# A change to a kernel

A Trainium2 kernel in raw Bass. Each change is traced through the code before it is run; then its result is given, and at the end why.

## The inputs

From the reference program:

~~~python
D_MODEL = 1024
BATCH = 1
SEQ = 256
DEPTH = 1
DEC_BATCH = 8
DEC_SEQ = 1
PAST_LEN = 2048
PAGE_SIZE = 128
GDN_HEADS = 4
GDN_DK = 128
GDN_DV = 128
CONV_WIDTH = 4
GDN_CHUNK = 64
MLA_HEADS = 4
MLA_NOPE = 128
MLA_ROPE = 64
MLA_V = 128
MLA_Q_RANK = 384
MLA_KV_RANK = 256
ROPE_THETA = 10000.0
Q_BLOCK = 128
MLA_SCALE = (MLA_NOPE + MLA_ROPE) ** -0.5
MEM_TOKENS = 256
X_HEADS = 4
X_HEAD_DIM = D_MODEL // X_HEADS
N_EXPERTS = 32
TOP_K = 4
D_FF = D_MODEL
SWIGLU_LIMIT = 7.0
SWIGLU_ALPHA = 1.702
NORM_EPS = 1e-6
GDN_QK_W = GDN_HEADS * GDN_DK
GDN_V_W = GDN_HEADS * GDN_DV
CONV_CH = 2 * GDN_QK_W + GDN_V_W
MLA_OUT_W = MLA_HEADS * MLA_V
MIX_WIDTH = GDN_V_W + MLA_OUT_W
IN_SPLITS = (CONV_CH, GDN_V_W, GDN_HEADS, GDN_HEADS, MLA_Q_RANK, MLA_KV_RANK, MLA_ROPE)
IN_COLS = CONV_CH + GDN_V_W + 2 * GDN_HEADS + MLA_Q_RANK + MLA_KV_RANK + MLA_ROPE
kernel_name = 'hybrid_gdn_mla_xmem_moe_step'
~~~

The reference program's inputs, by name, type and shape:

~~~text
x_prompt: float32 [1, 256, 1024]
x_sample: float32 [8, 1, 1024]
state_gdn: float32 [1, 8, 4, 128, 128]
state_conv: float32 [1, 8, 3, 1536]
cache_latent: float32 [160, 1, 128, 256]
cache_krope: float32 [160, 1, 128, 64]
page_table: int32 [8, 16]
cache_mem_k: float32 [1, 8, 256, 4, 256]
cache_mem_v: float32 [1, 8, 256, 4, 256]
mem_prompt: float32 [1, 256, 1024]
norm_mix: float32 [1, 1024]
w_in: float32 [1, 1024, 2760]
conv_w: float32 [1, 4, 1536]
a_log: float32 [1, 4]
dt_bias: float32 [1, 4]
gdn_norm: float32 [1, 128]
q_norm: float32 [1, 384]
w_uq: float32 [1, 384, 4, 192]
kv_norm: float32 [1, 256]
w_uk: float32 [1, 256, 4, 128]
w_uv: float32 [1, 256, 4, 128]
w_out: float32 [1, 1024, 1024]
norm_x: float32 [1, 1024]
mem_norm: float32 [1, 1024]
w_xq: float32 [1, 1024, 1024]
w_xk: float32 [1, 1024, 1024]
w_xv: float32 [1, 1024, 1024]
w_xo: float32 [1, 1024, 1024]
norm_ffn: float32 [1, 1024]
w_router: float32 [1, 1024, 32]
b_router: float32 [1, 32]
w_e1: float32 [1, 32, 1024, 2048]
b_e1: float32 [1, 32, 2048]
w_e2: float32 [1, 32, 1024, 1024]
b_e2: float32 [1, 32, 1024]
norm_final: float32 [1024]
~~~

## The kernel

This version passes the check below. Parts that the changes do not touch are left out, as marked.

~~~python
import numpy as np
import concourse.bass as bass
from concourse import mybir
F32 = mybir.dt.float32
BF16 = mybir.dt.bfloat16
I32 = mybir.dt.int32
ALU = mybir.AluOpType
ACT = mybir.ActivationFunctionType
AX = mybir.AxisListType.X
P = 128
D = 1024
KD = D // P
SEQ, DEC = 256, 8
TOK = SEQ + DEC
NT = 3
ROWS = (P, P, DEC)
H = 4
# ... lines 18 to 24 left out
QR, KVR, ROPE, NOPE = 384, 256, 64, 128
QK = NOPE + ROPE
PAST, PAGE = 2048, 128
NPAGE = PAST // PAGE
MLA_SCALE = QK ** -0.5
XD = 256
MEM = 256
NE, TOPK = 32, 4
SLOTS = 64
EPS = 1e-6
NEG = -1e30
LEVELS = 6
C_ID, C_ONE, C_TRI, C_BLK, C_LVL = 0, 128, 256, 384, 512
# ... lines 38 to 48 left out
ARENA = 45680
CACHED = (PAST // P) * (KVR + ROPE)
AT_WIN, AT_HEADS, AT_HIST = 0, 22528, 44032
V_CONV, V_MIX, V_MEM, V_X, V_FFN, V_Q, V_GDN, V_ALL = 0, 48, 56, 64, 72, 80, 83, 84
# ... lines 53 to 69 left out
    half = ROPE // 2
    freq = (1.0 / (np.float32(10000.0) ** (np.arange(half, dtype=np.float32) / np.float32(half)))).astype(np.float32)
    for t in range(NT):
        pos = (t * P + r if t < 2 else np.full(P, PAST)).astype(np.float32)
# ... lines 74 to 79 left out
    sel = np.repeat(np.tile(np.eye(NE, dtype=np.float32), (3, 1)), SLOTS, axis=1)
# ... lines 81 to 83 left out
        self.sem, self.n = sem, 0
    def link(self, eng, ins):
        self.n += 1
        ins.then_inc(self.sem, 1)
        eng.wait_ge(self.sem, self.n)
class Arena:
    def __init__(self, tensor, at):
        self.tensor, self.at = tensor, at
    def take(self, shape, dt=F32):
# ... lines 93 to 106 left out
def cols(t):
    return slice(t * P, t * P + ROWS[t])
def build(nc, x_prompt, x_sample, state_gdn, state_conv, cache_latent, cache_krope, page_table,
# ... lines 110 to 115 left out
    def sem(name, lasting=False):
        s = nc.alloc_semaphore(name)
        if not lasting:
            recent.append(s)
        return s
# ... lines 121 to 128 left out
    res = keep("res", [P, NT, D])
    xnT = keep("xnT", [P, KD, TOK])
    arena = keep("arena", [P, ARENA])
    small = keep("small", [P, 64])
    ps = nc.alloc_psum_tensor("ps", [P, 8, 512], F32)
    def c_(at, n=P, rows=P):
        return cst[0:rows, at:at + n]
    ident = c_(C_ID)
    dve_chain, act_chain, pool_chain = (Chain(sem(n, True)) for n in ("dve_steps", "act_steps", "pool_steps"))
# ... lines 138 to 148 left out
    def norm_steps(tag, src, tiles, gain_at, ready, ready_at, at, dst=None, kept=None, banks=range(8)):
        squared, varied, rooted, scaled = (sem(f"{tag}_{n}") for n in ("squared", "varied", "rooted", "scaled"))
        turned, emptied = sem(f"{tag}_turned"), sem(f"{tag}_emptied")
        place_of = Arena(arena, at)
        junk = place_of.take([P, D])
# ... lines 154 to 169 left out
        def scale(dve, i):
            t, place = tiles[i], i % 2 if kept is None else i
            if i >= 2 and kept is None:
                dve.wait_ge(turned, 2 * (i - 1))
            nc.vector.tensor_scalar(xs[0:ROWS[t], place, :], src[0:ROWS[t], t, :], small[0:ROWS[t], 8 + t:9 + t], None, ALU.mult).then_inc(scaled, 1)
# ... lines 175 to 184 left out
        def take_out(dve, i):
            r = ROWS[tiles[i]]
            for j in range(2):
                dve.wait_ge(turned, 2 * i + j + 1)
                nc.vector.tensor_tensor(dst[:, 4 * j:4 * j + 4, cols(tiles[i])],
                                        ps[:, banks[(2 * i + j) % nb], :].rearrange("p (k n) -> p k n", k=4)[:, :, 0:r],
                                        rep(vec[:, gain_at + 4 * j:gain_at + 4 * j + 4], [P, 4, r]), ALU.mult).then_inc(emptied, 1)
        return squares, factors, scale, turn, take_out
    def normed_transposed(tag, src, tiles, *rest_of, **named):
        squares, factors, scale, turn, take_out = norm_steps(tag, src, tiles, *rest_of, **named)
        with nc.Block() as block:
            @block.scalar
            def _(act):
                squares(act)
# ... lines 199 to 207 left out
            def _(pe):
                for i in range(len(tiles)):
                    turn(pe, i)
    with nc.Block() as block:
        squares, factors, scale, turn, take_out = norm_steps("mix", res, (0, 1, 2), V_MIX, x_loaded, 32, AT_HEADS, banks=range(6))
# ... lines 213 to 232 left out
        def _(pe):
            pe.wait_ge(const_loaded, 16)
            pe.wait_ge(vec_loaded, 7 * 16)
            pe.transpose(ps[:, 7, 0:V_ALL], vrow[:, :], c_(C_ID, V_ALL, V_ALL)).then_inc(vec_turned, 1)
            for i in range(NT):
                turn(pe, i)
# ... lines 239 to 265 left out
    S = keepers.take([P, H, P])
# ... lines 267 to 428 left out
        half = ROPE // 2
# ... lines 430 to 440 left out
    for _ in range(2):
# ... lines 442 to 468 left out
        def _(pool):
            pool.wait_ge(ml["idx"], 1)
            for b in range(2):
                load_sequence(pool, b)
# ... lines 473 to 513 left out
                nc.vector.tensor_copy(krT[0:ROPE, cols(t)], ps[0:ROPE, 2 * t + 1, 2 * P:2 * P + r]).then_inc(ml["moved"], 1)
# ... lines 515 to 633 left out
                nc.vector.tensor_scalar(sc[:, h, P:384], sc[:, h, P:384], total[:, 1:2], None, ALU.mult).then_inc(ap["probs"], 1)
            for h in range(H):
                dve.wait_ge(ap["turned"], h + 1)
                nc.vector.tensor_copy(pT[:, h, :], ps[:, h, 0:384]).then_inc(ap["pt_ready"], 1)
# ... lines 638 to 665 left out
        def _(sp):
            sp.dma_start(alog[:, :], a_log[0].partition_broadcast(P)).then_inc(decay_loaded, 16)
            sp.dma_start(dtb[:, :], dt_bias[0].partition_broadcast(P)).then_inc(decay_loaded, 16)
            sp.wait_ge(g1["rows_made"], 1)
            sp.dma_start(st[:, :, :], state_gdn[0].rearrange("b h k v -> k (b h) v")).then_inc(state_loaded, 16)
        @block.gpsimd
        def _(pool):
            load_sequence(pool, 2)
# ... lines 674 to 948 left out
        def _(pool):
            for k in range(STEP_SCAN):
                sampled_pool(pool, k)
# ... lines 952 to 986 left out
        def _(act):
            for k in range(STEP_SCAN, STEP_HEAD):
                sampled_act(act, k)
        @block.gpsimd
        def _(pool):
            for k in range(STEP_SCAN, STEP_HEAD):
                sampled_pool(pool, k)
# ... lines 994 to 1046 left out
    AT_WK, AT_MEMT, AT_MV, AT_WOUT, AT_WV, AT_WXQ, AT_WXO = 0, 8192, 10240, 12288, 20480, 28672, 36864
    AT_QX, AT_MKT = AT_WOUT + 3 * D, AT_WOUT + 3 * D + KD * TOK
    weight = lambda at: Arena(arena, at).take([P, KD, D])
    wk, wv, wout, wxq, wxo = (weight(at) for at in (AT_WK, AT_WV, AT_WOUT, AT_WXQ, AT_WXO))
    memt = Arena(arena, AT_MEMT).take([P, 2, D])
    mem_loaded, wkv_loaded, wout_loaded, wxq_loaded, wxo_loaded = (
        sem(n, True) for n in ("mem_loaded", "wkv_loaded", "wout_loaded", "wxq_loaded", "wxo_loaded"))
# ... lines 1054 to 1058 left out
        link = lambda ins: dve_chain.link(dve, ins)
# ... lines 1060 to 1072 left out
        def _(sp):
            load_w_out(sp, 0)
            store(sp, gdn_prompt[0, 0].rearrange("h k v -> k h v"), S[:, :, :])
            sp.wait_ge(sm["updated"], H)
            store(sp, gdn_sample[0].rearrange("b h k v -> k (b h) v"), st[:, :, :])
        @block.scalar
        def _(act):
            nc.scalar.activation(sig01, rest[:, 0:2, Z0:Z0 + H * P], ACT.Sigmoid).then_inc(gn["sig"], 1)
            for k in range(STEP_HEAD, STEP_REST):
                sampled_act(act, k)
        @block.gpsimd
        def _(pool):
            for k in range(STEP_HEAD, STEP_REST):
                sampled_pool(pool, k)
# ... lines 1087 to 1151 left out
        def _(sp):
            load_w_out(sp, 1)
            sp.wait_ge(sa["pv_done"], DEC)
            sp.dma_start(memt, mem_prompt[0].rearrange("(t p) d -> p t d", p=P)).then_inc(mem_loaded, 16)
            sp.dma_start(wk, w_xk[0].rearrange("(k p) n -> p k n", p=P)).then_inc(wkv_loaded, 16)
        @block.gpsimd
        def _(pool):
            for k in range(STEP_REST, STEPS):
                sampled_pool(pool, k)
        @block.scalar
        def _(act):
            nc.scalar.activation(sig, rest[:, 2:3, Z0:Z0 + H * P], ACT.Sigmoid).then_inc(gn["sig"], 1)
            act.wait_ge(gn["var"], 1)
            nc.scalar.activation(gw[:, 1, :], gw[:, 1, :], ACT.Sqrt).then_inc(gn["root"], 1)
            for k in range(STEP_REST, STEPS):
                sampled_act(act, k)
# ... lines 1168 to 1198 left out
    part = place.take([DEC, 4, H])
# ... lines 1200 to 1228 left out
        nc.scalar.activation(part, part, ACT.Exp, scale=MLA_SCALE)
        nc.scalar.activation(own, own, ACT.Exp, scale=MLA_SCALE).then_inc(jn["exp"], 1)
    def join_weights(dve):
        link = lambda ins: dve_chain.link(dve, ins)
# ... lines 1233 to 1261 left out
    def add_projection(tag, src, w, loaded, at, sync, vector, tensor=no_more, scalar=no_more):
        made = sem(f"{tag}_made")
        with nc.Block() as block:
            @block.sync
            def _(sp):
                sync(sp)
            @block.scalar
            def _(act):
                scalar(act)
# ... lines 1271 to 1310 left out
    squares, factors, scale, turn, take_out = norm_steps("mem", memt, (0, 1), V_MEM, mem_loaded, 16, AT_WXO + KD * MEM, dst=memT, banks=(5, 6))
# ... lines 1312 to 1337 left out
    qxT = Arena(arena, AT_QX).take([P, KD, TOK])
    oxT = xnT
    G = 4
    Kx = Arena(arena, AT_WK).take([P, G, 2, D])
    Vx = Arena(arena, AT_WV).take([P, G, 2, D])
    kx_loaded = [sem(f"xkey{b}_loaded") for b in range(G)]
    vx_loaded = sem("xvalue_loaded")
    squares, factors, scale, turn, take_out = norm_steps("x", res, (0, 1, 2), V_X, x_loaded, 64, AT_WOUT, banks=(6, 7))
# ... lines 1346 to 1380 left out
        def _(act):
            squares(act)
# ... lines 1383 to 1403 left out
    def fill(sp, n, e):
        s, x = n % RING, n % 2
        if n < 16:
            k = n // 2
            src = w_e1[0, bass.ds(e + x, 1), k * P:(k + 1) * P, :].rearrange("a p n -> (a p) n")
            sp.dma_start(ring[s], src).then_inc(full[s], 16)
        else:
            k = 2 * ((n - 16) // 2)
            src = w_e2[0, bass.ds(e + x, 1), k * P:(k + 2) * P, :].rearrange("a (k p) n -> p (a k) n", p=P)
            sp.dma_start(ring[s].rearrange("p (k n) -> p k n", k=2), src).then_inc(full[s], 16)
    after_wxq = Arena(arena, AT_WXQ)
    scx = after_wxq.take([P, 8, MEM])
    pTx = after_wxq.take([P, H, 2, SEQ])
    X_SCALE = XD ** -0.5
    cx = {n: sem("cross_" + n) for n in ("q_made", "q_moved", "scored", "max", "exp", "probs", "turned", "pt_ready", "out", "out_moved")}
    with nc.Block() as block:
        @block.sync
        def _(sp):
            sp.dma_start(wxo, w_xo[0].rearrange("(k p) n -> p k n", p=P)).then_inc(wxo_loaded, 16)
            for n in range(2):
                fill(sp, n, 0)
        @block.tensor
        def _(pe):
            pe.wait_ge(wxq_loaded, 16)
            for c in range(KD):
                if c >= 4:
# ... lines 1430 to 1453 left out
        def _(act):
# ... lines 1455 to 1458 left out
            for h in range(H):
                act.wait_ge(cx["max"], h + 1)
                for i in (2 * h, 2 * h + 1):
                    last = nc.scalar.activation(scx[:, i, :], ps[:, 4 + h, (i % 2) * MEM:(i % 2 + 1) * MEM], ACT.Exp,
                                                bias=small[:, 30 + i:31 + i], scale=X_SCALE, accum_out=small[:, 38 + i:39 + i])
                last.then_inc(cx["exp"], 1)
        @block.vector
        def _(dve):
# ... lines 1467 to 1473 left out
            for h in range(H):
# ... lines 1475 to 1479 left out
                nc.vector.tensor_tensor(scx[:, 2 * h:2 * h + 2, :], scx[:, 2 * h:2 * h + 2, :], rep(total, [P, 2, MEM]), ALU.mult).then_inc(cx["probs"], 1)
            for h in range(H):
                dve.wait_ge(cx["turned"], h + 1)
                nc.vector.tensor_copy(pTx[:, h, :, :].rearrange("p s n -> p (s n)"), ps[:, h, :]).then_inc(cx["pt_ready"], 1)
# ... lines 1484 to 1598 stand in the diff
    sel = early_moe.take([P, NT, NE])
    gate = early_moe.take([P, NT, NE])
    slot = early_moe.take([P, NT, MAXR * NE + 2])
    cnt = early_moe.take([P, 16])
# ... lines 1603 to 1627 stand in the diff
    glu = late_moe.take([P, D])
    lin = late_moe.take([P, D])
    sg = late_moe.take([P, D])
    aT = late_moe.take([P, KD, P])
# ... lines 1632 to 1640 stand in the diff
    lp = {n: sem("pair_" + n) for n in ("picked", "gated", "gathered", "xe_ready", "gt_turned", "gt_ready", "glu", "clipped", "joined", "sig", "act", "a_turned",
                                        "a_act", "a_dve", "y_act", "y_dve", "combined", "added")}
# ... lines 1643 to 1650 left out
    def last_pair(eng):
        return eng.value_load(rounds[0:1, 1:2], min_val=PAIRS - 1, max_val=MAXR * PAIRS - 1)
# ... lines 1653 to 1665 stand in the diff
            with sp.Fori(0, nr * PAIRS - 1) as it:
                e = sp.snap((it % PAIRS) * 2)
# ... lines 1668 to 1679 left out
        def _(pe):
# ... lines 1681 to 1735 left out
            def combine(it):
                pe.wait_ge(lp["y_act"], it + 1)
                pe.wait_ge(lp["y_dve"], it + 1)
                for t in range(2):
                    for c in range(2):
                        pe.matmul(ps[:, COMBINE_BANKS[2 * t + c], :], gT[:, t, :], ye[:, c * 512:(c + 1) * 512],
                                  start=True, stop=True).then_inc(lp["combined"], 1)
                pe.wait_ge(lp["added"], it * ADDS + (ADDS + 1))
                for j in range(4):
# ... lines 1745 to 1758 stand in the diff
                    last = pe.matmul(ps[0:ROWS[t], bank, 0:NE], xT[:, k, cols(t)], wr[:, k, :], start=(k == 0), stop=(k == KD - 1))
                if KD - 1 in steps:
                    last.then_inc(mo["logits"], 1)
            def positions(t, bank, before):
                r = ROWS[t]
# ... lines 1764 to 1809 stand in the diff
            pe.wait_ge(mo["pick_loaded"], 16)
            pe.wait_ge(mo["bias_ready"], 1)
# ... lines 1812 to 1835 left out
        def _(act):
            def pair(it):
# ... lines 1838 to 1841 left out
                nc.scalar.activation(sg[:, :], glu[:, :], ACT.Sigmoid, scale=1.702).then_inc(lp["sig"], 1)
                act.wait_ge(lp["a_turned"], it + 1)
                nc.scalar.copy(aT[:, 0:4, :].rearrange("p k n -> p (k n)"), ps[:, 6, :]).then_inc(lp["a_act"], 1)
                wait_y(act, it)
                nc.scalar.copy(ye[:, 0:512], ps[:, 4, :]).then_inc(lp["y_act"], 1)
# ... lines 1847 to 1890 stand in the diff
            act.wait_ge(mo["squared"], 1)
            root(1)
            for half in range(2):
                act.wait_ge(mo["scaled"], 3 + half)
# ... lines 1895 to 1911 left out
        @block.gpsimd
# ... lines 1913 to 1929 stand in the diff
                for half in range(2):
                    pool.wait_ge(mo["part"], 5 + 2 * i + half)
                    take_off(1, x_part(1, i), 512 * half, 512 * (half + 1))
# ... lines 1933 to 1943 stand in the diff
                link(nc.vector.reciprocal(stat[0:ROWS[t], 9 + t:10 + t], stat[0:ROWS[t], 6 + t:7 + t]))
            def choose(t, bank):
                r = ROWS[t]
                link(nc.vector.scalar_tensor_tensor(LG[0:r, t, 0:NE], ps[0:r, bank, 0:NE], stat[0:r, 9 + t:10 + t], br[0:r, :], ALU.mult, ALU.add))
# ... lines 1948 to 1951 left out
                nc.vector.tensor_tensor(sel[0:r, t, :], LR[0:r, t, 0:NE], LG[0:r, t, 0:NE], ALU.not_equal).then_inc(mo["sel"], 1)
            def place_in(t, bank):
# ... lines 1954 to 1960 left out
            def first_picks(t):
                for x in range(2):
                    q = ROWS[t] if t < 2 else QROWS
                    last = nc.vector.tensor_scalar(picked[0:q, t, 64 * x:64 * x + 64], c_(C_IOTA, SLOTS, q), slot[0:q, t, x:x + 1], None, ALU.is_equal)
                return last
            def first_gates():
                for x in range(2):
                    for t in range(NT):
                        q = ROWS[t] if t < 2 else QROWS
# ... lines 1970 to 2039 stand in the diff
            link(nc.vector.tensor_scalar(cnt[:, 6:7], cnt[:, 7:8], float(NE // 2), -1.0, ALU.mult, ALU.add))
            nc.vector.tensor_copy(rounds[:, 0:1], cnt[:, 7:8])
            nc.vector.tensor_copy(rounds[:, 1:2], cnt[:, 6:7]).then_inc(mo["rounds"], 1)
# ... lines 2043 to 2065 left out
                nc.vector.scalar_tensor_tensor(lin[:, :], lin[:, :], 1.0, glu[:, :], ALU.add, ALU.mult).then_inc(lp["joined"], 1)
# ... lines 2067 to 2107 left out
    with nc.Block() as block:
        place = Arena(arena, AT_MOE)
        nf, junk = place.take([P, D]), place.take([P, D])
# ... lines 2111 to 2121 left out
        def _(act):
            for t in range(NT):
                act_chain.link(act, nc.scalar.activation(junk[0:ROWS[t], :], res[0:ROWS[t], t, :], ACT.Square, accum_out=small[0:ROWS[t], t:t + 1]))
            nc.scalar.copy(small[:, 3:4], small[:, 3:4]).then_inc(fn["sq"], 1)
            act.wait_ge(fn["var"], 1)
            nc.scalar.activation(small[:, 4:7], small[:, 4:7], ACT.Sqrt).then_inc(fn["root"], 1)
# ... lines 2128 to 2156 left out
~~~

## The check

Each version is built for the chip and then run in the instruction-level simulator with its race detector on. The run must end, and the outputs must be finite and agree with the reference within bounds. A version can fail by a data race, a semaphore race, a deadlock, NaN or inf, wrong values, a read of memory that it has not written, or a refusal by the build. The simulator fills memory that was never written with NaN and refuses most reads of bytes that still belong to an earlier tile. The race detector takes semaphore waits and drains, with what follows from them, as order. Queue order serves between TensorE's matmuls and transposes, except in the row-tile case below; on another engine it does not order a compute instruction's write after an earlier compute instruction's read, whatever the distance. It also counts as data races, when nothing orders them, two engines on one PSUM bank and 32-partition quadrant, reads included; two matmuls from different row tiles of one tiling mode into one bank and quadrant; and two Pool instructions in which different Q7 cores both read or both write the same 16 partitions, the cores being counted from each operand's start partition. A wait on an engine's compute instruction covers its earlier compute instructions. Most reads of SBUF or PSUM bytes last written under another tensor's name are refused, padding included.

## Change 1, to the kernel above

~~~diff
--- before.py
+++ after.py
@@ -1484,115 +1484,20 @@
             for k in range(KD):
                 dve.wait_ge(cx["out"], k + 1)
                 nc.vector.tensor_copy(oxT[:, k, 0:SEQ], ps[:, 4 + k % 4, 0:SEQ]).then_inc(cx["out_moved"], 1)
-    after_wxq = Arena(arena, AT_WXQ)
-    KTx = after_wxq.take([P, 2, KD, MEM])
-    qpad = after_wxq.take([P, KD, DEC, 32])
-    pS = after_wxq.take([P, MEM])
-    pST = after_wxq.take([P, 2, P])
-    oS = after_wxq.take([P, D])
-    sx = {n: sem("scross_" + n) for n in ("q_ready", "turned", "moved_act", "moved_dve", "scored", "max", "exp", "probs", "p_turned", "pt_ready",
-                                          "out", "o_moved", "o_turned", "o_done")}
-    with nc.Block() as block:
-        @block.sync
-        def _(sp):
-            for n in (2, 3):
-                fill(sp, n, 0)
-            for b in range(G):
-                sp.wait_ge(sx["scored"], b + 1)
-                sp.dma_start(Kx[:, b], cache_mem_k[0, G + b].rearrange("(s p) h n -> p s (h n)", p=P)).then_inc(kx_loaded[b], 16)
-            sp.wait_ge(sx["out"], 1)
-            sp.dma_start(Vx, cache_mem_v[0, G:2 * G].rearrange("b (s p) h n -> p b s (h n)", p=P)).then_inc(vx_loaded, 16)
-            for b in range(G):
-                sp.wait_ge(sx["scored"], G + b + 1)
-                fill(sp, 4 + b, 0)
-        @block.tensor
-        def _(pe):
-            pe.wait_ge(sx["q_ready"], 1)
-            for g in range(2):
-                for b in range(G):
-                    n = g * G + b
-                    pe.wait_ge(kx_loaded[b], 16 * (g + 1))
-                    for s in range(2):
-                        m = 2 * n + s
-                        if m >= 2:
-                            pe.wait_ge(sx["moved_act"], m - 1)
-                            pe.wait_ge(sx["moved_dve"], m - 1)
-                        if g and b == 0:
-                            pe.wait_ge(sx["o_done"], g)
-                        for k in range(KD):
-                            last = pe.transpose(ps[:, 2 * (m % 2) + k // 4, (k % 4) * P:(k % 4 + 1) * P], Kx[:, b, s, k * P:(k + 1) * P], ident)
-                        last.then_inc(sx["turned"], 1)
-                    pe.wait_ge(sx["moved_act"], 2 * n + 2)
-                    pe.wait_ge(sx["moved_dve"], 2 * n + 2)
-                    for k in range(KD):
-                        last = pe.matmul(ps[32 * b:32 * b + 32, 4, 0:MEM], qpad[:, k, n, :], KTx[:, n % 2, k, :],
-                                         start=(k == 0), stop=(k == KD - 1), tile_position=(0, 32 * b))
-                    last.then_inc(sx["scored"], 1)
-                pe.wait_ge(sx["probs"], g + 1)
-                for s in range(2):
-                    last = pe.transpose(ps[:, 5, s * P:(s + 1) * P], pS[:, s * P:(s + 1) * P], ident)
-                last.then_inc(sx["p_turned"], 1)
-                pe.wait_ge(sx["pt_ready"], g + 1)
-                pe.wait_ge(vx_loaded, 16 * (g + 1))
-                for j in range(2):
-                    for s in range(2):
-                        for b in range(G):
-                            last = pe.matmul(ps[32 * b:32 * b + 32, 6 + j, :], pST[:, s, 32 * b:32 * b + 32], Vx[:, b, s, j * 512:(j + 1) * 512],
-                                             start=(s == 0), stop=(s == 1), tile_position=(0, 32 * b))
-                last.then_inc(sx["out"], 1)
-                pe.wait_ge(sx["o_moved"], g + 1)
-                for k in range(KD):
-                    last = pe.transpose(ps[:, 2 + k // 4, (k % 4) * P:(k % 4 + 1) * P], oS[:, k * P:(k + 1) * P], ident)
-                last.then_inc(sx["o_turned"], 1)
-        @block.scalar
-        def _(act):
-            for g in range(2):
-                for m in range(2 * G * g, 2 * G * (g + 1)):
-                    act.wait_ge(sx["turned"], m + 1)
-                    n = m // 2
-                    if n >= 2:
-                        act.wait_ge(sx["scored"], n - 1)
-                    nc.scalar.copy(KTx[:, n % 2, 0:4, (m % 2) * P:(m % 2 + 1) * P], ps[:, 2 * (m % 2), :].rearrange("p (k n) -> p k n", k=4)).then_inc(sx["moved_act"], 1)
-                act.wait_ge(sx["max"], g + 1)
-                nc.scalar.activation(pS[:, :], ps[:, 4, 0:MEM], ACT.Exp, bias=small[:, 46:47], scale=X_SCALE, accum_out=small[:, 47:48]).then_inc(sx["exp"], 1)
-                act.wait_ge(sx["out"], g + 1)
-                nc.scalar.copy(oS.rearrange("p (a n) -> p a n", a=2), ps[:, 6:8, :]).then_inc(sx["o_moved"], 1)
-        @block.vector
-        def _(dve):
-            link = lambda ins: dve_chain.link(dve, ins)
-            link(nc.vector.memset(qpad, 0.0))
-            for h in range(H):
-                last = nc.vector.tensor_copy(qpad[:, 2 * h:2 * h + 2, :, h], qxT[:, 2 * h:2 * h + 2, SEQ:TOK])
-            last.then_inc(sx["q_ready"], 1)
-            for g in range(2):
-                for m in range(2 * G * g, 2 * G * (g + 1)):
-                    dve.wait_ge(sx["turned"], m + 1)
-                    n = m // 2
-                    if n >= 2:
-                        dve.wait_ge(sx["scored"], n - 1)
-                    nc.vector.tensor_copy(KTx[:, n % 2, 4:8, (m % 2) * P:(m % 2 + 1) * P], ps[:, 2 * (m % 2) + 1, :].rearrange("p (k n) -> p k n", k=4)).then_inc(sx["moved_dve"], 1)
-                dve.wait_ge(sx["scored"], G * (g + 1))
-                link(nc.vector.tensor_reduce(small[:, 46:47], ps[:, 4, 0:MEM], AX, ALU.max))
-                nc.vector.tensor_scalar(small[:, 46:47], small[:, 46:47], -X_SCALE, None, ALU.mult).then_inc(sx["max"], 1)
-                dve.wait_ge(sx["exp"], g + 1)
-                link(nc.vector.reciprocal(small[:, 48:49], small[:, 47:48]))
-                nc.vector.tensor_scalar(pS[:, :], pS[:, :], small[:, 48:49], None, ALU.mult).then_inc(sx["probs"], 1)
-                dve.wait_ge(sx["p_turned"], g + 1)
-                nc.vector.tensor_copy(pST[:, :, :].rearrange("p s n -> p (s n)"), ps[:, 5, 0:2 * P]).then_inc(sx["pt_ready"], 1)
-                dve.wait_ge(sx["o_turned"], g + 1)
-                for h in range(H):
-                    src = ps[:, 2 + h // 2, :].rearrange("p (k b n) -> p k b n", k=4, b=G)[:, 2 * (h % 2):2 * (h % 2) + 2, :, h]
-                    last = nc.vector.tensor_copy(oxT[:, 2 * h:2 * h + 2, SEQ + g * G:SEQ + (g + 1) * G], src)
-                last.then_inc(sx["o_done"], 1)
-    early_moe = Arena(arena, AT_WXQ)
+    sx = {n: sem("scross_" + n) for n in ("cleared", "q_ready", "turned", "moved_act", "moved_dve", "scored", "max", "exp", "probs", "p_turned",
+                                          "pt_ready", "out", "o_moved_act", "o_moved_dve", "o_turned", "o_done")}
     XPARTS = 3
     MAXR = -(-TOK // SLOTS)
     PAIRS = NE // 2
     QROWS = 32 * (XPARTS - 1) + DEC
+    early_moe = Arena(arena, AT_WXQ)
     b1 = early_moe.take([3 * NE, 3 * D], BF16)
     pick = early_moe.take([3 * NE, NE * SLOTS], BF16)
     wr = early_moe.take([P, KD, NE])
     br = early_moe.take([P, NE])
+    AT_XP = early_moe.at
+    xp = early_moe.take([P, 2, XPARTS, D], BF16)
+    AT_SMALL = early_moe.at
     LG = early_moe.take([P, NT, NE + 8])
     LR = early_moe.take([P, NT, NE + 8])
     top = early_moe.take([P, NT, 8])
@@ -1603,25 +1508,33 @@
     stat = early_moe.take([P, 16])
     rounds = early_moe.take([P, 2], I32)
     resq = early_moe.take([P, D // 4])
-    AT_XP = early_moe.at
-    xp = early_moe.take([P, 2, XPARTS, D], BF16)
+    AT_LEFT_S = early_moe.at
     left_s = early_moe.take([DEC, D])
     assert early_moe.at <= AT_WXO
     bias = Arena(arena, AT_XP).take([3 * NE, 3 * D])
     late_xp = Arena(arena, AT_XP + XPARTS * D // 2)
-    junk = late_xp.take([P, D])
+    junk_1 = late_xp.take([P, D])
     middle = late_xp.take([DEC, D], BF16)
     assert late_xp.at <= AT_XP + XPARTS * D
+    after_wxq = Arena(arena, AT_WXQ)
+    KTx = after_wxq.take([P, 2, KD, MEM])
+    qpad = after_wxq.take([P, KD, DEC, 32])
+    assert after_wxq.at <= AT_LEFT_S
     after_mkT = Arena(arena, AT_MKT + KD * MEM)
     picked = after_mkT.take([P, NT, P], BF16)
     gated = after_mkT.take([P, NT, P])
     gT = after_mkT.take([P, NT, P])
     assert after_mkT.at <= AT_WV
+    before_picked = Arena(arena, AT_MKT + KD * MEM)
+    pS = before_picked.take([P, MEM])
+    pST = before_picked.take([P, 2, 16, H])
     xq = Arena(arena, AT_WXO + KD * D).take([P, D], BF16)
     after_ring = Arena(arena, AT_WOUT + 2048)
     xT = after_ring.take([P, KD, TOK])
+    AT_LEFT_0 = after_ring.at
     left_0 = after_ring.take([P, D])
     assert after_ring.at <= AT_MKT
+    outs = [Arena(arena, at).take([P, 2, D // 2]) for at in (AT_LEFT_S, AT_LEFT_0)]
     late_moe = Arena(arena, AT_WXO)
     AT_MOE = AT_WXO
     left_1 = late_moe.take([P, D])
@@ -1632,9 +1545,9 @@
     ye = late_moe.take([P, D])
     xe = late_moe.take([P, KD, P])
     left = (left_0, left_1, left_s)
-    ORDER = (0, 2, 1)
+    junk = (left_0, junk_1, left_s)
     mo = {n: sem("moe_" + n, n.endswith("loaded")) for n in (
-        "r_loaded", "b_loaded", "pick_loaded", "bias_cast", "bias_left", "bias_ready", "router_ready", "cleared", "xq_cleared", "made", "joined", "squared", "first_half",
+        "r_loaded", "b_loaded", "pick_loaded", "bias_cast", "bias_left", "bias_ready", "bias_rest", "router_ready", "cleared", "made", "joined", "squared", "first_half",
         "rooted", "scaled", "turned", "moved", "part", "left", "parts_ready", "logits", "top", "sel", "exp", "exps", "pos", "total", "rounds")}
     def x_part(t, i):
         return xp[:, t, i, :] if t < 2 else xq[32 * i:32 * i + DEC, :]
@@ -1653,13 +1566,25 @@
     with nc.Block() as block:
         @block.sync
         def _(sp):
+            for n in (2, 3):
+                fill(sp, n, 0)
+            for b in range(G):
+                sp.wait_ge(sx["scored"], b + 1)
+                sp.dma_start(Kx[:, b], cache_mem_k[0, G + b].rearrange("(s p) h n -> p s (h n)", p=P)).then_inc(kx_loaded[b], 16)
+            for b in range(G):
+                sp.wait_ge(sx["scored"], G + b + 1)
+                sp.dma_start(Kx[:, b], cache_mem_v[0, G + b].rearrange("(s p) h n -> p s (h n)", p=P)).then_inc(kx_loaded[b], 16)
             sp.dma_start(wr, w_router[0].rearrange("(k p) n -> p k n", p=P)).then_inc(mo["r_loaded"], 16)
             sp.dma_start(br, b_router[0].partition_broadcast(P)).then_inc(mo["r_loaded"], 16)
             for i in range(3):
                 sp.dma_start(bias[i * NE:(i + 1) * NE, 0:2 * D], b_e1[0]).then_inc(mo["b_loaded"], 16)
                 sp.dma_start(bias[i * NE:(i + 1) * NE, 2 * D:3 * D], b_e2[0]).then_inc(mo["b_loaded"], 16)
             sp.dma_start(pick, const_bf16).then_inc(mo["pick_loaded"], 16)
+            sp.wait_ge(sx["out"], 1)
             for n in range(8, RING):
+                fill(sp, n, 0)
+            sp.wait_ge(sx["out"], 2)
+            for n in range(4, 8):
                 fill(sp, n, 0)
             sp.wait_ge(mo["rounds"], 1)
             nr = n_rounds(sp)
@@ -1745,14 +1670,32 @@
                     last = pe.matmul(ps[32 * j:32 * j + 32, 6, 0:D // 4], gT[:, 2, 0:32], ye[:, j * D // 4:(j + 1) * D // 4],
                                      start=True, stop=True, tile_position=(0, 32 * j))
                 last.then_inc(lp["combined"], 1)
-            def project(t, n, steps):
+            def turn_keys(m):
+                n, s = m // 2, m % 2
+                if s == 0:
+                    pe.wait_ge(kx_loaded[n % G], 16 * (n // G + 1))
+                if m >= 2:
+                    pe.wait_ge(sx["moved_act"], m - 1)
+                    pe.wait_ge(sx["moved_dve"], m - 1)
+                for k in range(KD):
+                    last = pe.transpose(ps[:, 2 * (m % 2) + k // 4, (k % 4) * P:(k % 4 + 1) * P], Kx[:, n % G, s, k * P:(k + 1) * P], ident)
+                last.then_inc(sx["turned"], 1)
+            def score(n):
+                pe.wait_ge(sx["moved_act"], 2 * n + 2)
+                pe.wait_ge(sx["moved_dve"], 2 * n + 2)
+                for j in range(2):
+                    for h in range(H):
+                        last = pe.matmul(ps[32 * h:32 * h + 32, 4, 0:MEM], qpad[:, 2 * h + j, n, :], KTx[:, n % 2, 2 * h + j, :],
+                                         start=(n == 0 and j == 0), stop=(n == DEC - 1 and j == 1), tile_position=(0, 32 * h))
+                last.then_inc(sx["scored"], 1)
+            def project(t, n, bank, steps):
                 for k in steps:
-                    last = pe.matmul(ps[:, 2 * t + n, :], oxT[:, k, cols(t)], wxo[:, k, n * 512:(n + 1) * 512], start=(k == 0), stop=(k == KD - 1))
+                    last = pe.matmul(ps[:, bank, :], oxT[:, k, cols(t)], wxo[:, k, n * 512:(n + 1) * 512], start=(k == 0), stop=(k == KD - 1))
                 if KD - 1 in steps:
                     last.then_inc(mo["made"], 1)
-            def turn(t, half):
+            def turn(t, half, bank):
                 for k in range(4):
-                    last = pe.transpose(ps[:, 5 + half, k * P:(k + 1) * P], res[:, t, (4 * half + k) * P:(4 * half + k + 1) * P], ident)
+                    last = pe.transpose(ps[:, bank, k * P:(k + 1) * P], res[:, t, (4 * half + k) * P:(4 * half + k + 1) * P], ident)
                 last.then_inc(mo["turned"], 1)
             def logits(t, bank, steps):
                 for k in steps:
@@ -1764,46 +1707,77 @@
                 for i, j in enumerate(before):
                     pe.matmul(ps[0:r, bank, 64:64 + NE], c_(C_ONE, r), sel[:, j, :], start=(i == 0), stop=False)
                 pe.matmul(ps[0:r, bank, 64:64 + NE], c_(C_BEF, r, r), sel[0:r, t, :], start=not before, stop=True).then_inc(mo["pos"], 1)
+            for m in range(2 * DEC):
+                turn_keys(m)
+                if m == 2:
+                    pe.wait_ge(sx["q_ready"], 1)
+                if m >= 2 and m % 2 == 0:
+                    score(m // 2 - 1)
+            score(DEC - 1)
             pe.wait_ge(wxo_loaded, 16)
-            for n in range(2):
-                project(0, n, range(KD))
+            project(0, 0, 0, range(KD))
+            pe.wait_ge(sx["probs"], 1)
+            for s in range(2):
+                last = pe.transpose(ps[:, 5, s * P:(s + 1) * P], pS[:, s * P:(s + 1) * P], ident)
+            last.then_inc(sx["p_turned"], 1)
+            project(0, 1, 1, range(KD))
+            pe.wait_ge(sx["pt_ready"], 1)
+            pe.wait_ge(vx_loaded, 16)
+            for g in range(2):
+                for b in range(G if g else 0):
+                    pe.wait_ge(kx_loaded[b], 48)
+                for j in range(2):
+                    for s in range(2):
+                        for b in range(G):
+                            n = g * G + b
+                            last = pe.matmul(ps[32 * b:32 * b + 32, (6, 2)[g] + j, :], pST[:, s, n:n + 8, :].rearrange("p b h -> p (b h)"),
+                                             (Vx, Kx)[g][:, b, s, j * 512:(j + 1) * 512], start=(s == 0), stop=(s == 1), tile_position=(0, 32 * b))
+                last.then_inc(sx["out"], 1)
+            pe.wait_ge(mo["joined"], 2)
+            for half in range(2):
+                turn(0, half, 4 + half)
+            project(1, 0, 0, range(0, 4))
+            for g in range(2):
+                pe.wait_ge(sx["o_moved_act"], g + 1)
+                pe.wait_ge(sx["o_moved_dve"], g + 1)
+                for k in range(KD):
+                    last = pe.transpose(ps[:, (6, 2)[g] + k // 4, (k % 4) * P:(k % 4 + 1) * P], outs[g][:, k // 4, (k % 4) * P:(k % 4 + 1) * P], ident)
+                last.then_inc(sx["o_turned"], 1)
+            pe.wait_ge(mo["router_ready"], 1)
+            pe.wait_ge(mo["moved"], 2)
+            logits(0, 1, range(KD))
+            project(1, 0, 0, range(4, KD))
+            pe.wait_ge(sx["o_done"], 1)
             for k in range(KD):
                 for j in range(4):
                     last = pe.matmul(ps[32 * j:32 * j + DEC, 4, 0:D // 4], oxT[:, k, cols(2)], wxo[:, k, j * D // 4:(j + 1) * D // 4],
                                      start=(k == 0), stop=(k == KD - 1), tile_position=(0, 32 * j))
             last.then_inc(mo["made"], 1)
-            pe.wait_ge(mo["joined"], 2)
-            for half in range(2):
-                turn(0, half)
-            pe.wait_ge(mo["joined"], 3)
+            project(1, 1, 5, range(0, 3))
+            pe.wait_ge(mo["joined"], 4)
             for k in range(KD):
-                last = pe.transpose(ps[:, 7, k * DEC:(k + 1) * DEC], res[0:DEC, 2, k * P:(k + 1) * P], c_(C_ID, DEC, DEC))
+                last = pe.transpose(ps[:, 6, k * DEC:(k + 1) * DEC], res[0:DEC, 2, k * P:(k + 1) * P], c_(C_ID, DEC, DEC))
             last.then_inc(mo["turned"], 1)
-            project(1, 0, range(0, 4))
-            pe.wait_ge(mo["router_ready"], 1)
-            pe.wait_ge(mo["moved"], 2)
-            logits(0, 0, range(KD))
+            pe.wait_ge(mo["sel"], 1)
+            positions(0, 1, ())
+            project(1, 1, 5, range(3, 5))
+            turn(1, 0, 2)
             pe.wait_ge(mo["moved"], 3)
-            logits(2, 1, range(KD))
-            project(1, 0, range(4, KD))
-            project(1, 1, range(0, 5))
-            pe.wait_ge(mo["joined"], 4)
-            turn(1, 0)
-            pe.wait_ge(mo["sel"], 1)
-            positions(0, 0, ())
+            logits(2, 7, range(KD))
+            project(1, 1, 5, range(5, 7))
             pe.wait_ge(mo["sel"], 2)
-            positions(2, 1, (0,))
-            project(1, 1, range(5, KD))
+            positions(2, 7, (0,))
+            project(1, 1, 5, range(7, KD))
             pe.wait_ge(mo["moved"], 4)
-            logits(1, 7, range(0, 4))
+            logits(1, 0, range(0, 4))
             pe.wait_ge(mo["joined"], 5)
-            turn(1, 1)
+            turn(1, 1, 3)
             pe.wait_ge(mo["moved"], 5)
-            logits(1, 7, range(4, KD))
+            logits(1, 0, range(4, KD))
             pe.wait_ge(mo["sel"], 3)
-            positions(1, 2, (0, 2))
+            positions(1, 4, (0, 2))
             for t in range(NT):
-                last = pe.matmul(ps[:, 3, 0:NE], c_(C_ONE), sel[:, t, :], start=(t == 0), stop=(t == NT - 1))
+                last = pe.matmul(ps[:, 5, 0:NE], c_(C_ONE), sel[:, t, :], start=(t == 0), stop=(t == NT - 1))
             last.then_inc(mo["total"], 1)
             pe.wait_ge(mo["parts_ready"], NT)
             gather(0)
@@ -1847,44 +1821,54 @@
             def squares(t, half=None):
                 a, b = (0, D) if half is None else (512 * half, 512 * (half + 1))
                 at = 3 if half == 0 else t
-                return nc.scalar.activation(junk[0:ROWS[t], a:b], res[0:ROWS[t], t, a:b], ACT.Square, accum_out=stat[0:ROWS[t], at:at + 1])
+                return nc.scalar.activation(junk[t][0:ROWS[t], a:b], res[0:ROWS[t], t, a:b], ACT.Square, accum_out=stat[0:ROWS[t], at:at + 1])
             def root(t):
                 bias_at = 5 if t == 1 else 4
                 nc.scalar.activation(stat[0:ROWS[t], 6 + t:7 + t], stat[0:ROWS[t], t:t + 1], ACT.Sqrt, scale=1.0 / D,
                                      bias=stat[0:ROWS[t], bias_at:bias_at + 1]).then_inc(mo["rooted"], 1)
             def cast_part(t, i, a=0, b=D):
                 return nc.scalar.copy(x_part(t, i)[:, a:b], left[t][:, a:b])
+            for m in range(2 * DEC):
+                act.wait_ge(sx["turned"], m + 1)
+                n = m // 2
+                if n >= 2:
+                    act.wait_ge(sx["scored"], n - 1)
+                nc.scalar.copy(KTx[:, n % 2, 0:4, (m % 2) * P:(m % 2 + 1) * P], ps[:, 2 * (m % 2), :].rearrange("p (k n) -> p k n", k=4)).then_inc(sx["moved_act"], 1)
+            act.wait_ge(sx["max"], 1)
+            nc.scalar.activation(pS[:, :], ps[:, 4, 0:MEM], ACT.Exp, bias=small[:, 46:47], scale=X_SCALE, accum_out=small[:, 47:48]).then_inc(sx["exp"], 1)
             act.wait_ge(mo["cleared"], 1)
             act_chain.link(act, nc.scalar.activation(stat[:, 12:13], stat[:, 4:5], ACT.Sqrt))
+            act.wait_ge(mo["joined"], 2)
+            act_chain.link(act, squares(0))
+            root(0)
+            for g in range(2):
+                act.wait_ge(sx["out"], g + 1)
+                nc.scalar.copy(outs[g][:, 0], ps[:, (6, 2)[g], :]).then_inc(sx["o_moved_act"], 1)
             act.wait_ge(mo["b_loaded"], 6 * 16)
             nc.scalar.copy(b1[:, :], bias[:, :]).then_inc(mo["bias_cast"], 1)
+            act.wait_ge(mo["scaled"], 1)
+            cast_part(0, 0).then_inc(mo["part"], 1)
             act.wait_ge(mo["bias_left"], 1)
             nc.scalar.copy(b1[NE:2 * NE, :], bias[NE:2 * NE, :])
             nc.scalar.copy(b1[2 * NE:3 * NE, :], bias[2 * NE:3 * NE, :]).then_inc(mo["bias_cast"], 1)
-            act.wait_ge(mo["bias_left"], 2)
+            act.wait_ge(mo["left"], 1)
+            cast_part(0, 1).then_inc(mo["part"], 1)
+            act.wait_ge(mo["joined"], 4)
+            act_chain.link(act, squares(2))
+            root(2)
+            act.wait_ge(mo["scaled"], 2)
+            cast_part(2, 0).then_inc(mo["part"], 1)
+            act.wait_ge(mo["bias_rest"], 1)
             nc.scalar.copy(b1[2 * NE:3 * NE, :], bias[2 * NE:3 * NE, :]).then_inc(mo["bias_ready"], 1)
             act.wait_ge(mo["bias_ready"], 1)
-            act.wait_ge(mo["joined"], 2)
-            act_chain.link(act, squares(0))
-            root(0)
-            act.wait_ge(mo["joined"], 3)
-            act_chain.link(act, squares(2))
-            root(2)
-            act.wait_ge(mo["scaled"], 1)
-            cast_part(0, 0).then_inc(mo["part"], 1)
-            act.wait_ge(mo["scaled"], 2)
-            act.wait_ge(mo["xq_cleared"], 1)
-            cast_part(2, 0).then_inc(mo["part"], 1)
-            act.wait_ge(mo["left"], 1)
-            cast_part(0, 1).then_inc(mo["part"], 1)
             act.wait_ge(mo["left"], 2)
+            cast_part(0, 2).then_inc(mo["parts_ready"], 1)
+            act.wait_ge(mo["left"], 3)
             cast_part(2, 1)
             nc.scalar.copy(middle, left_s).then_inc(mo["part"], 1)
-            act.wait_ge(mo["left"], 3)
-            cast_part(0, 2).then_inc(mo["parts_ready"], 1)
             act.wait_ge(mo["left"], 4)
             cast_part(2, 2).then_inc(mo["parts_ready"], 1)
-            act.wait_ge(mo["joined"], 4)
+            act.wait_ge(mo["joined"], 3)
             squares(1, 0).then_inc(mo["first_half"], 1)
             act.wait_ge(mo["joined"], 5)
             act_chain.link(act, squares(1, 1))
@@ -1913,17 +1897,24 @@
         def _(pool):
             def take_off(t, part, a=0, b=D):
                 nc.gpsimd.tensor_tensor(left[t][:, a:b], left[t][:, a:b], part[:, a:b], ALU.subtract).then_inc(mo["left"], 1)
-            nc.gpsimd.memset(xq, 0.0).then_inc(mo["xq_cleared"], 1)
+            nc.gpsimd.memset(qpad, 0.0).then_inc(sx["cleared"], 1)
+            nc.gpsimd.memset(xq, 0.0)
+            pool.wait_ge(sx["scored"], DEC)
+            nc.gpsimd.memset(LG[:, :, NE:NE + 8], 3 * NEG)
+            nc.gpsimd.memset(sel[:, :, :], 0.0)
+            nc.gpsimd.memset(slot, -1.0)
+            nc.gpsimd.memset(resq, 0.0)
+            nc.gpsimd.memset(gT[:, 2, :], 0.0)
+            nc.gpsimd.memset(gate[:, :, :], 0.0)
+            nc.gpsimd.memset(stat[:, 4:5], EPS).then_inc(mo["cleared"], 1)
             pool.wait_ge(mo["bias_cast"], 1)
             nc.gpsimd.tensor_tensor(bias[:, :], bias[:, :], b1[:, :], ALU.subtract).then_inc(mo["bias_left"], 1)
-            pool.wait_ge(mo["bias_cast"], 2)
-            nc.gpsimd.tensor_tensor(bias[2 * NE:3 * NE, :], bias[2 * NE:3 * NE, :], b1[2 * NE:3 * NE, :], ALU.subtract).then_inc(mo["bias_left"], 1)
             pool.wait_ge(mo["part"], 1)
             take_off(0, x_part(0, 0))
             pool.wait_ge(mo["part"], 2)
+            take_off(0, x_part(0, 1))
+            pool.wait_ge(mo["part"], 3)
             take_off(2, x_part(2, 0))
-            pool.wait_ge(mo["part"], 3)
-            take_off(0, x_part(0, 1))
             pool.wait_ge(mo["part"], 4)
             take_off(2, middle)
             for i in range(2):
@@ -1933,11 +1924,11 @@
         @block.vector
         def _(dve):
             link = lambda ins: dve_chain.link(dve, ins)
-            def join(t, n):
+            def join(t, n, bank):
                 r = res[:, t, n * 512:(n + 1) * 512]
-                nc.vector.tensor_tensor(r, r, ps[:, 2 * t + n, :], ALU.add).then_inc(mo["joined"], 1)
-            def take_out(t, half):
-                nc.vector.tensor_copy(xT[:, 4 * half:4 * half + 4, cols(t)], ps[:, 5 + half, :].rearrange("p (k n) -> p k n", k=4)).then_inc(mo["moved"], 1)
+                nc.vector.tensor_tensor(r, r, ps[:, bank, :], ALU.add).then_inc(mo["joined"], 1)
+            def take_out(t, half, bank):
+                nc.vector.tensor_copy(xT[:, 4 * half:4 * half + 4, cols(t)], ps[:, bank, :].rearrange("p (k n) -> p k n", k=4)).then_inc(mo["moved"], 1)
             def scale(t, a=0, b=D):
                 nc.vector.tensor_scalar(left[t][:, a:b], res[0:ROWS[t], t, a:b], stat[0:ROWS[t], 9 + t:10 + t], None, ALU.mult).then_inc(mo["scaled"], 1)
             def factor(t):
@@ -1970,70 +1961,98 @@
                         last = nc.vector.tensor_scalar(gated[0:q, t, 64 * x:64 * x + 64], c_(C_IOTA, SLOTS, q), slot[0:q, t, x:x + 1],
                                                        gate[0:q, t, x:x + 1], ALU.is_equal, ALU.mult)
                 last.then_inc(lp["gated"], 1)
-            nc.vector.memset(stat[:, 4:5], EPS).then_inc(mo["cleared"], 1)
-            nc.vector.memset(LG[:, :, NE:NE + 8], 3 * NEG)
-            nc.vector.memset(sel[:, :, :], 0.0)
-            nc.vector.memset(slot, -1.0)
-            nc.vector.memset(resq, 0.0)
-            nc.vector.memset(gT[:, 2, :], 0.0)
-            link(nc.vector.memset(gate[:, :, :], 0.0))
+            def take_keys(m):
+                dve.wait_ge(sx["turned"], m + 1)
+                n = m // 2
+                if n >= 2:
+                    dve.wait_ge(sx["scored"], n - 1)
+                nc.vector.tensor_copy(KTx[:, n % 2, 4:8, (m % 2) * P:(m % 2 + 1) * P], ps[:, 2 * (m % 2) + 1, :].rearrange("p (k n) -> p k n", k=4)).then_inc(sx["moved_dve"], 1)
+            take_keys(0)
+            dve.wait_ge(sx["cleared"], 1)
+            for n in range(2 * H):
+                strip = qpad[:, n].rearrange("p b c -> p (b c)")[:, 0:33 * (DEC - 1) + 1:33]
+                last = nc.vector.tensor_copy(strip, qxT[:, n, SEQ:TOK])
+            last.then_inc(sx["q_ready"], 1)
+            for m in range(1, 2 * DEC):
+                take_keys(m)
+            dve.wait_ge(sx["scored"], DEC)
+            link(nc.vector.tensor_reduce(small[:, 46:47], ps[:, 4, 0:MEM], AX, ALU.max))
+            nc.vector.tensor_scalar(small[:, 46:47], small[:, 46:47], -X_SCALE, None, ALU.mult).then_inc(sx["max"], 1)
+            dve.wait_ge(sx["exp"], 1)
+            link(nc.vector.reciprocal(small[:, 48:49], small[:, 47:48]))
+            nc.vector.tensor_scalar(pS[:, :], pS[:, :], small[:, 48:49], None, ALU.mult).then_inc(sx["probs"], 1)
+            dve.wait_ge(mo["made"], 1)
+            join(0, 0, 0)
+            dve.wait_ge(sx["p_turned"], 1)
+            nc.vector.tensor_copy(pST.rearrange("p s b h -> p s h b"), ps[:, 5, 0:2 * P].rearrange("p (s h b) -> p s h b", s=2, h=H)[:, :, :, 0:16]).then_inc(sx["pt_ready"], 1)
+            dve.wait_ge(mo["made"], 2)
+            join(0, 1, 1)
+            dve.wait_ge(mo["rooted"], 1)
+            factor(0)
+            for g in range(2):
+                dve.wait_ge(sx["out"], g + 1)
+                nc.vector.tensor_copy(outs[g][:, 1], ps[:, (6, 2)[g] + 1, :]).then_inc(sx["o_moved_dve"], 1)
+            for half in range(2):
+                dve.wait_ge(mo["turned"], half + 1)
+                take_out(0, half, 4 + half)
             dve.wait_ge(mo["r_loaded"], 32)
             nc.vector.tensor_tensor(wr, wr, rep(vec[:, V_FFN:V_FFN + KD], [P, KD, NE]), ALU.mult).then_inc(mo["router_ready"], 1)
-            for n in range(2):
-                dve.wait_ge(mo["made"], n + 1)
-                join(0, n)
+            for g in range(2):
+                dve.wait_ge(sx["o_turned"], g + 1)
+                for h in range(H):
+                    src = ps[:, (6, 2)[g] + h // 2, :].rearrange("p (k b n) -> p k b n", k=4, b=G)[:, 2 * (h % 2):2 * (h % 2) + 2, :, h]
+                    last = nc.vector.tensor_copy(oxT[:, 2 * h:2 * h + 2, SEQ + g * G:SEQ + (g + 1) * G], src)
+            last.then_inc(sx["o_done"], 1)
+            scale(0)
+            dve.wait_ge(mo["cleared"], 1)
+            dve.wait_ge(mo["logits"], 1)
+            choose(0, 1)
             dve.wait_ge(mo["made"], 3)
+            join(1, 0, 0)
+            dve.wait_ge(mo["bias_cast"], 2)
+            nc.vector.tensor_tensor(bias[2 * NE:3 * NE, :], bias[2 * NE:3 * NE, :], b1[2 * NE:3 * NE, :], ALU.subtract).then_inc(mo["bias_rest"], 1)
+            dve.wait_ge(mo["made"], 4)
             for j in range(4):
                 r = res[0:DEC, 2, j * D // 4:(j + 1) * D // 4]
                 last = nc.vector.tensor_tensor(r, r, ps[32 * j:32 * j + DEC, 4, 0:D // 4], ALU.add)
             last.then_inc(mo["joined"], 1)
-            dve.wait_ge(mo["rooted"], 1)
-            factor(0)
-            scale(0)
-            for half in range(2):
-                dve.wait_ge(mo["turned"], half + 1)
-                take_out(0, half)
             dve.wait_ge(mo["turned"], 3)
-            nc.vector.tensor_copy(xT[:, :, cols(2)], ps[:, 7, 0:KD * DEC].rearrange("p (k n) -> p k n", k=KD)).then_inc(mo["moved"], 1)
+            nc.vector.tensor_copy(xT[:, :, cols(2)], ps[:, 6, 0:KD * DEC].rearrange("p (k n) -> p k n", k=KD)).then_inc(mo["moved"], 1)
             dve.wait_ge(mo["rooted"], 2)
             factor(2)
             scale(2)
+            dve.wait_ge(mo["turned"], 4)
+            take_out(1, 0, 2)
+            dve.wait_ge(mo["logits"], 2)
+            choose(2, 7)
+            dve.wait_ge(mo["first_half"], 1)
+            nc.vector.tensor_scalar(stat[:, 5:6], stat[:, 3:4], 1.0 / D, EPS, ALU.mult, ALU.add).then_inc(mo["squared"], 1)
+            dve.wait_ge(mo["pos"], 1)
+            link(place_in(0, 1))
+            first_picks(0)
             for j in range(4):
                 nc.vector.tensor_copy(resq[32 * j:32 * j + DEC, :], res[0:DEC, 2, j * D // 4:(j + 1) * D // 4])
-            dve.wait_ge(mo["logits"], 1)
-            choose(0, 0)
-            dve.wait_ge(mo["made"], 4)
-            join(1, 0)
-            dve.wait_ge(mo["logits"], 2)
-            choose(2, 1)
-            dve.wait_ge(mo["first_half"], 1)
-            nc.vector.tensor_scalar(stat[:, 5:6], stat[:, 3:4], 1.0 / D, EPS, ALU.mult, ALU.add).then_inc(mo["squared"], 1)
-            dve.wait_ge(mo["turned"], 4)
-            take_out(1, 0)
-            dve.wait_ge(mo["pos"], 1)
-            link(place_in(0, 0))
-            first_picks(0)
-            dve.wait_ge(mo["pos"], 2)
-            link(place_in(2, 1))
-            for i in range(1, XPARTS):
-                last = nc.vector.tensor_copy(slot[32 * i:32 * i + DEC, 2, :], slot[0:DEC, 2, :])
-            link(last)
-            first_picks(2)
             dve.wait_ge(mo["made"], 5)
-            join(1, 1)
+            join(1, 1, 5)
             dve.wait_ge(mo["turned"], 5)
-            take_out(1, 1)
+            take_out(1, 1, 3)
             dve.wait_ge(mo["rooted"], 3)
             factor(1)
             for half in range(2):
                 scale(1, 512 * half, 512 * (half + 1))
             dve.wait_ge(mo["logits"], 3)
-            choose(1, 7)
+            choose(1, 0)
+            dve.wait_ge(mo["pos"], 2)
+            link(place_in(2, 7))
+            for i in range(1, XPARTS):
+                last = nc.vector.tensor_copy(slot[32 * i:32 * i + DEC, 2, :], slot[0:DEC, 2, :])
+            link(last)
+            first_picks(2)
             dve.wait_ge(mo["pos"], 3)
-            link(place_in(1, 2))
+            link(place_in(1, 4))
             first_picks(1).then_inc(lp["picked"], 1)
             dve.wait_ge(mo["total"], 1)
-            link(nc.vector.tensor_reduce(cnt[:, 6:7], ps[:, 3, 0:NE], AX, ALU.max))
+            link(nc.vector.tensor_reduce(cnt[:, 6:7], ps[:, 5, 0:NE], AX, ALU.max))
             link(nc.vector.memset(cnt[:, 7:8], 1.0))
             for i in range(1, MAXR):
                 link(nc.vector.scalar_tensor_tensor(cnt[:, 7:8], cnt[:, 6:7], float(SLOTS * i), cnt[:, 7:8], ALU.is_gt, ALU.add))
~~~

### Trace

1. The diff in order:
 - The separate sampled-cross block goes. With it go its barrier, `o_moved` and the per-group softmax.
 - Layout: `AT_XP`/`xp` move ahead of the small tiles. KTx and qpad overlay them, pS/pST overlay picked/gated, and `outs` overlays left_s and left_0. junk becomes per tile. `bias` stays at `AT_XP`.
 - Semaphores: `xq_cleared` goes. `cleared` (cross), `bias_rest`, `o_moved_act` and `o_moved_dve` come.
 - Sync: Kx refills with K, then with V, then bias and router loads, then fills 8.. and 4..7.
 - Tensor: turn_keys, score, project with explicit banks, sampled PV, a new order of logits and positions.
 - Scalar: key moves, exp, root(0), outs, bias and part casts in a new order.
 - Pool: memsets, one bias subtraction, reordered take_offs.
 - Vector: key moves, strip copy, softmax, joins, the second bias subtraction, choose.

2. Layout in 4-byte columns. AT_WXQ=28672. b1 takes 1536, pick 1024, wr 256, br 32, so AT_XP=31520. xp takes 2*3*1024/2=3072, ending at 34592. The small tiles are LG 120, LR 120, top 24, sel 96, gate 96, slot 3*162=486, cnt 16, stat 16, rounds 2, resq 256: 1232 in all. So AT_LEFT_S=35824 and left_s ends at 36848, below 36864. KTx is 28672..32768 and qpad 32768..34816, below 35824. The asserts hold.

3. Do the DMAs into wr, bias and pick hit live KTx or qpad? Sync first waits `sx["scored"]` up to G+3+1=8. PE reaches 8 only after all 16 moves and q_ready. Pool's LG memset (34592..34712, inside qpad) also waits `scored` at DEC=8. Both are ordered.

4. Scores. The strip step of 33 hits 0,33,...,231, so qpad[:,k,b,b]=q of sample b. For n=0, j=0, start clears each head's own quadrant of bank 4; n=3 adds row 3; n=7, j=1 ends. Rows 8..31 of each quadrant stay zero and finite. Each head is a different column tile with the same row tile, so the bank rule is met, and no other matmul touches bank 4 meanwhile. The Trainium skill's PSUM page says first_mm clears bits by bank and quadrant, which suits this.

5. Probabilities. pS.T has columns 32h+b; the copy keeps b 0..15 as pST[s,b,h]. For n=7 the slice 7:15 fits in 16. Output row 32b+h takes head h of sample n, and the later `[..., h]` selection picks it. V of samples 4..7 is in Kx, awaited at 48 on each semaphore (loads 1, 2 and 3). The shapes and counts are right.

6. Does qxT (15360..17472) survive until its read? xT is 14336..16448 and left_0 is 16448..17472. DVE's strip reads precede q_ready, PE waits it, and DVE, like ACT through joined, is later than scored 8. pS/pST (19520..19904) lie under picked/gated; DVE has waited p_turned and out 2 before first_picks. Closed.

7. outs[1] is left_0, which ACT's squares(0) also writes as junk. DVE writes the second half after `rooted` 1, and root(0) follows the chained square. scale(0) comes after o_turned 2. outs[0] is left_s; squares(2) waits joined 4, which is later than o_turned. Closed.

8. Wait cycles. PE's project(0,0) gives made 1. DVE gives probs first, then joins; p_turned, pt_ready, made 2 and joined 2 follow. PV needs kx_loaded 48, whose loads need only scored 8. Fills 8.. wait out 1, fills 4..7 wait out 2. No cycle appears. made 3 is project(1,0), made 4 the sampled rows, made 5 project(1,1); the joins match.

9. The xq wait that was removed: ACT's cast_part(2,0) writes xq. ACT waited `mo["cleared"]` 1, whose increment is on a later Pool instruction than `memset(xq, 0.0)`. A wait on an engine's compute instruction covers its earlier compute instructions, so this is ordered.

10. Bias against parts. `bias = Arena(arena, AT_XP).take([3 * NE, 3 * D])` covers 31520..34592 on partitions 0..95. x_part(0,0)=xp[:,0,0,:] covers 31520..32032 on all 128. The removed order put `act.wait_ge(mo["bias_ready"], 1)` before any cast_part. The new ACT order is:
 - `nc.scalar.copy(b1[:, :], bias[:, :]).then_inc(mo["bias_cast"], 1)`
 - `act.wait_ge(mo["scaled"], 1)`
 - `cast_part(0, 0).then_inc(mo["part"], 1)`
 - `act.wait_ge(mo["bias_left"], 1)`
 Pool waits bias_cast 1 and then reads and writes all of bias, increasing bias_left. Is the cast behind Pool's subtraction? Only `scaled` 1 stands between. DVE's scale(0) waits turned, scored, the cross cleared, exp, made, p_turned, rooted, out, r_loaded and o_turned. PE behind these waits joined, moved, o_moved, router_ready and loads. ACT's outs and root(0) precede the b1 copy. Nothing there waits bias_left or anything later on Pool; the Pool increments involved come before the subtraction. So ACT writes 31520..32032 while Pool reads and writes the same bytes on partitions 0..95, unordered.

11. A second pair in that place: ACT's copy reads bias and then ACT's cast writes its first 512 columns. Could scaled 1 cover the copy? DVE waits on ACT only up to o_moved_act 2, which precedes the copy, so it does not. Queue order does not serve for a write after a read on ACT.

12. Further on: cast_part(0,1) writes 32032..32544 after bias_left 1 and left 1, yet ACT's own second bias cast and DVE's `bias_rest` subtraction and ACT's final copy still read rows 64..95 of these columns. DVE's subtraction waits bias_cast 2 and not any part, so this overlaps too. Values of b1's lower parts would also be damaged by bf16 bit patterns of the normed tokens.

13. Weighing: the softmax, PV, outs and xq changes close on their waits. The overlay of bias with xp does not: its guard bias_ready now follows the casts. The missing order holds on every schedule, and the race precedes any output comparison, so a data race is the expected first failure, with wrong biases behind it.

Verdict before the run: it fails with a data race (chance of passing: 4 in 100).

### Result

The version failed with a data race.

~~~text
RaceCondition: Single-core race (core 0)
WRITE(arena) without proper synchronization with prior op WRITE(arena) which is Pool instruction #31, but this WRITE is only synchronized with Pool instructions through #29.
Prior Instruction I-5650 :  PL TensorTensor wait:S[moe_bias_cast]>=1 out=[dt.float32@arena_set+31520:[[45680, 96], [1, 3072]]] in=[dt.float32@arena_set+31520:[[45680, 96], [1, 3072]], dt.bfloat16@arena_set+57344:[[91360, 96], [1, 3072]]] op=AluOpType.subtract  update:S[moe_bias_left]++1
Current Instruction I-5558 : ACT TensorCopy wait:S[moe_scaled]>=1 out=[dt.bfloat16@arena_set+63040:[[91360, 128], [1, 1024]]] in=[dt.float32@arena_set+16448:[[45680, 128], [1, 1024]]]  update:S[moe_part]++1
~~~

## Trying a fix

Step 10 found this fault. The prior write, I-5650, is Pool's subtraction over `bias` at float column 31520; the current one, I-5558, is `cast_part(0, 0)` at bf16 element 63040, the same byte. ACT knows Pool only through #29, not #31. All `bias` work must precede the casts.

~~~diff
--- before.py
+++ after.py
@@ -1847,9 +1847,12 @@
             act.wait_ge(mo["b_loaded"], 6 * 16)
             nc.scalar.copy(b1[:, :], bias[:, :]).then_inc(mo["bias_cast"], 1)
-            act.wait_ge(mo["scaled"], 1)
-            cast_part(0, 0).then_inc(mo["part"], 1)
             act.wait_ge(mo["bias_left"], 1)
             nc.scalar.copy(b1[NE:2 * NE, :], bias[NE:2 * NE, :])
             nc.scalar.copy(b1[2 * NE:3 * NE, :], bias[2 * NE:3 * NE, :]).then_inc(mo["bias_cast"], 1)
+            act.wait_ge(mo["bias_rest"], 1)
+            nc.scalar.copy(b1[2 * NE:3 * NE, :], bias[2 * NE:3 * NE, :]).then_inc(mo["bias_ready"], 1)
+            act.wait_ge(mo["bias_ready"], 1)
+            act.wait_ge(mo["scaled"], 1)
+            cast_part(0, 0).then_inc(mo["part"], 1)
             act.wait_ge(mo["left"], 1)
             cast_part(0, 1).then_inc(mo["part"], 1)
@@ -1859,7 +1862,4 @@
             act.wait_ge(mo["scaled"], 2)
             cast_part(2, 0).then_inc(mo["part"], 1)
-            act.wait_ge(mo["bias_rest"], 1)
-            nc.scalar.copy(b1[2 * NE:3 * NE, :], bias[2 * NE:3 * NE, :]).then_inc(mo["bias_ready"], 1)
-            act.wait_ge(mo["bias_ready"], 1)
             act.wait_ge(mo["left"], 2)
             cast_part(0, 2).then_inc(mo["parts_ready"], 1)
~~~

`bias_ready` follows both subtractions and every ACT copy of `bias`, so waiting for it before the first cast closes both pairs of steps 10 and 11 and the overlap of step 12. DVE reaches `bias_rest` without any `part` or `left`, so no cycle appears, and the order of `part` is kept. The remaining risk is a second fault the first one hid, such as the left-out `gather` against the total now in bank 5; a pass is likelier. Chance of passing: 80 in 100.

The patched version passed the check.

The pass confirms that the guard's order was what failed, and that the rest of the change holds in the simulator; the patched version was not run on a chip. It cures the fault and gives up the overlap of the normed-token casts with the bias chain. "All `bias` work must precede the casts" is too wide: `cast_part(2, 0)` writes `xq`, and `bias` off `xp` would also do. The forecast's `gather` risk guessed at left-out lines.

## Why change 1 failed

Two unordered accesses by different engines to the same bytes race when either writes; the message reports two writes. Before the change, ACT's waits on `bias_left` 2 and `bias_ready` 1 stood ahead of every part cast.

The Trainium skill's overview calls unsynchronized engine access to the same memory a real hazard. If Pool finishes first, the cast destroys bias values that ACT copies next; if later, its subtraction overwrites the token parts.

The trace in hindsight. One detail of step 10 is false: PE waits `router_ready` and `mo["moved"]` 2 only after it has given `o_turned` 2, so these waits do not stand behind `scaled` 1. The slip only adds waits to the walk, so its conclusion stands.

Step 10 decided the case, by its walk showing that `scaled` 1 covers nothing as late as the subtraction. Recounted, the layout sums of step 2 hold.

The further pairs of steps 11 and 12 are not named by the message, and no run tested them alone. The patched version orders both through `bias_ready`, with `bias` still over `xp`. The first result stopped at one race and could not settle the closures of steps 3 to 9; the patched version's pass bears them out in the simulator.

To carry over. When writes are reordered around a scratch buffer that overlays their destination, check that the wait which guarded the overlay (here `bias_left` and `bias_ready`) still precedes the first write to the shared columns, or that the wait left in its place reaches the last user on every engine.
